# Dependency-free TensorE matmuls beside the closing loads, with one PSUM scratch tensor fewer for ScalarE and an added completion semaphore

A Trainium2 kernel in Tile, reviewed for correctness before it was run.

## The reference

~~~python
import numpy as np
def setup_inputs():
    batch, seq, dim = 32, 512, 1024
    return {
        "x": np.random.randn(batch, seq, dim).astype(np.float32),
        "divisor": float(dim),
    }
def reference(x: np.ndarray, divisor: float) -> np.ndarray:
    return (np.sum(x, axis=-1) / divisor).astype(np.float32)
import numpy as _np_drawn
_drawn = setup_inputs
def setup_inputs():
    _np_drawn.random.seed(247205658)
    return _drawn()
~~~

## The kernel before

This version passed the check below.

~~~python
from contextlib import ExitStack
import concourse.bass as bass
import concourse.tile as tile
from concourse import bass_utils, mybir
from concourse._compat import with_exitstack
F32 = mybir.dt.float32
ADD = mybir.AluOpType.add
COPY = mybir.ActivationFunctionType.Copy
AX = mybir.AxisListType.X
SP = mybir.EngineType.SP
def start_loads_at_once(nc):
    first, body = nc.main_func.blocks[0], nc.main_func.blocks[1]
    loads = []
    for i in body.instructions:
        if i.engine == SP:
            if type(i).__name__ != "InstDMACopy" or (i.sync_info and i.sync_info.on_wait):
                break
            loads.append(i)
    names = {i.name for i in loads}
    assert names
    body.instructions = [i for i in body.instructions if i.name not in names]
    at = next(
        k for k, i in enumerate(first.instructions) if i.engine == SP and type(i).__name__ == "InstDrain"
    )
    first.instructions = first.instructions[:at] + loads + first.instructions[at:]
@with_exitstack
def kernel_body(
    ctx: ExitStack,
    tc: tile.TileContext,
    x: bass.AP,
    divisor: float,
    out: bass.AP,
):
    nc = tc.nc
    nc.at_finalize(start_loads_at_once)
    xf = x.flatten_outer_dims()
    N, D = xf.shape
    P = nc.NUM_PARTITIONS
    scale = 1.0 / float(divisor)
    J = N // P
    assert J * P == N
    F, L = 15, 16
    M = J - F - L
    W = M + L
    x_first = bass.AP(tensor=x.tensor, offset=0, ap=[[F * D, P], [D, F], [1, D]])
    x_main = bass.AP(tensor=x.tensor, offset=P * F * D, ap=[[W * D, P], [D, M], [1, D]])
    x_last = bass.AP(tensor=x.tensor, offset=P * F * D + M * D, ap=[[W * D, P], [D, L], [1, D]])
    o_first = bass.AP(tensor=out.tensor, offset=0, ap=[[F, P], [1, F]])
    o_main = bass.AP(tensor=out.tensor, offset=P * F, ap=[[W, P], [1, M]])
    o_last = bass.AP(tensor=out.tensor, offset=P * F + M, ap=[[W, P], [1, L]])
    def room(name, *shape):
        return nc.alloc_sbuf_tensor(name, [P, *shape], F32).ap()
    base = -(-nc.sbuf_base // 32) * 32
    room("pad", -base % 1024 // 4)
    assert nc.sbuf_base % 1024 == 0
    c = 512
    bulk = [room(f"bulk{i}", r, D) for i, r in enumerate((16, 16, 16))]
    pa = room("pa", D + c)
    pb = room("pb", D - c + 16)[:, : D - c + 2]
    res0 = room("res0", F)
    res = room("res", M)
    fin = room("fin", L)
    junk = [nc.alloc_psum_tensor(f"junk{i}", [P, D], F32).ap() for i in range(4)]
    loads = []
    sems = {}
    def sem(name):
        sems[name] = nc.alloc_semaphore(name)
        return sems[name]
    in_bulk = [sem(f"in_bulk{i}") for i in range(3)]
    in_pa, in_pb = (sem(f"in_{n}") for n in ("pa", "pb"))
    out_first, out_main = sem("out_first"), sem("out_main")
    dve, act, pool = sem("by_dve"), sem("by_act"), sem("by_pool")
    done = sem("done")
    landed = nc.alloc_semaphore("landed")
    n = 0
    main = [(2, 0)] + [(16, 0)] * 5 + [(15, 4)]
    first = [(15, 6)]
    last = [(10, 4), (4, 1)]
    assert sum(r for r, _ in first) == F
    assert sum(r for r, _ in main) == M and sum(r for r, _ in last) == L - 2
    for part, src, dst, by in (
        (main, x_main, res, 1.0), (first, x_first, res0, 1.0), (last, x_last, fin, scale)
    ):
        j = 0
        for rows, on_act in part:
            t, s, slot = bulk[n % 3][:, :rows, :], in_bulk[n % 3], n
            n += 1
            loads.append((t, s, src[:, j : j + rows, :], on_act, dst[:, j : j + rows], by, slot))
            j += rows
    for t, s, src, *_ in loads[:3]:
        i = nc.sync.dma_start(out=t, in_=src).then_inc(s, 16)
        tc.no_tile_sem_insts.add(i.ins.name)
    tc.close()
    tc.compile()
    done_dve, done_act = {}, {}
    d = a = 0
    for k, (t, s, src, on_act, dst, by, slot) in enumerate(loads):
        rows = t.shape[1]
        d += 1 if by == 1.0 else rows - on_act
        a += on_act
        done_dve[k], done_act[k] = d, a
    arrived, seen = [], {}
    for t, s, *_ in loads:
        seen[s.num] = seen.get(s.num, 0) + 16
        arrived.append(seen[s.num])
    for k, (t, s, src, on_act, dst, by, slot) in enumerate(loads):
        if k < 3:
            continue
        if slot is not None:
            nc.sync.wait_ge(dve, done_dve[k - 3])
            if done_act[k - 3]:
                nc.sync.wait_ge(act, done_act[k - 3])
            nc.sync.wait_ge(s, arrived[k] - 16)
        nc.sync.dma_start(out=t, in_=src).then_inc(s, 16)
    x_two = bass.AP(tensor=x.tensor, offset=x_last.offset + (L - 2) * D, ap=[[W * D, P], [1, 2 * D]])
    nc.sync.dma_start(out=pa, in_=x_two[:, : D + c]).then_inc(in_pa, 16)
    nc.sync.dma_start(out=pb[:, : D - c], in_=x_two[:, D + c :]).then_inc(in_pb, 16)
    nc.sync.wait_ge(pool, 2)
    nc.sync.dma_start(out=o_main, in_=res).then_inc(out_main, 16)
    nc.sync.wait_ge(pool, 3)
    nc.sync.dma_start(out=o_first, in_=res0).then_inc(out_first, 16)
    nc.gpsimd.memset(pb[:, D - c :], 0.0).then_inc(pool)
    k = len(main) - 1
    nc.gpsimd.wait_ge(dve, done_dve[k])
    nc.gpsimd.wait_ge(act, done_act[k])
    nc.gpsimd.tensor_scalar_mul(out=res, in0=res, scalar1=scale).then_inc(pool)
    k += len(first)
    nc.gpsimd.wait_ge(act, done_act[k])
    nc.gpsimd.wait_ge(dve, done_dve[k])
    nc.gpsimd.tensor_scalar_mul(out=res0, in0=res0, scalar1=scale).then_inc(pool)
    a = 0
    def row_on_act(src, by, dst, count):
        if a >= len(junk):
            nc.scalar.wait_ge(act, a - len(junk) + 1)
        nc.scalar.activation(junk[a % len(junk)], src, COPY, scale=by, accum_out=dst).then_inc(count)
    for k, (t, s, src, on_act, dst, by, slot) in enumerate(loads):
        rows = t.shape[1]
        for r in range(rows - on_act, rows):
            if r == rows - on_act:
                nc.scalar.wait_ge(s, arrived[k])
            row_on_act(t[:, r, :], by, dst[:, r : r + 1], act)
            a += 1
    nc.scalar.wait_ge(in_pa, 16)
    row_on_act(pa[:, :D], scale, fin[:, L - 2 : L - 1], done)
    def both_halves(dst, src, by):
        h = src.shape[-1] // 2
        return nc.vector.tensor_tensor_reduce(
            out=src[:, :h], in0=src[:, :h], in1=src[:, h:], scale=by, scalar=0.0,
            op0=ADD, op1=ADD, accum_out=dst,
        )
    for k, (t, s, src, on_act, dst, by, slot) in enumerate(loads):
        m = t.shape[1] - on_act
        nc.vector.wait_ge(s, arrived[k])
        if by == 1.0:
            nc.vector.reduce_sum(out=dst[:, :m], in_=t[:, :m, :], axis=AX).then_inc(dve)
        else:
            for r in range(m):
                both_halves(dst[:, r : r + 1], t[:, r, :], by).then_inc(dve)
    nc.vector.wait_ge(in_pa, 16)
    nc.vector.wait_ge(pool, 1)
    both_halves(pb[:, D - c : D - c + 1], pa[:, D:], 1.0).then_inc(dve)
    d += 1
    nc.vector.wait_ge(in_pb, 16)
    nc.vector.wait_ge(dve, d)
    both_halves(fin[:, L - 1 :], pb, scale).then_inc(done)
    nc.sync.wait_ge(done, 2)
    nc.sync.dma_start(out=o_last, in_=fin).then_inc(landed, 16)
    for s in (out_first, out_main):
        nc.sync.wait_ge(s, 16)
    ids = [s.num for s in sems.values()]
    assert max(ids) - min(ids) + 1 == len(ids)
    nc.sync.sem_clear(range(min(ids), max(ids) + 1))
    nc.sync.wait_ge(landed, 16).then_inc(landed, -16)
_INS = ['x', 'divisor']
_OUTS = [((32, 512), 'float32')]
_NUMBERS = {'divisor': 1024.0}
def kernel(**inputs):
    import numpy as _np
    import concourse.bacc as _bacc
    import concourse.tile as _tile
    from concourse import mybir as _mybir
    from concourse.bass_utils import run_bass_kernel_spmd as _run
    nc = _bacc.Bacc("TRN2", target_bir_lowering=False, num_devices=1)
    arrays, args = {}, []
    for name in _INS:
        if name in _NUMBERS:
            args.append(_NUMBERS[name])
            continue
        a = _np.ascontiguousarray(inputs[name])
        if a.dtype.kind in "iu":
            a = a.astype(_np.int64)
        arrays[f"in_{name}_dram"] = a
        args.append(nc.dram_tensor(f"in_{name}_dram", a.shape, _mybir.dt.from_np(a.dtype), kind="ExternalInput").ap())
    for i, (shape, dtype) in enumerate(_OUTS):
        dt = _mybir.dt.from_np(_np.dtype(dtype))
        args.append(nc.dram_tensor(f"out_{i}_dram", shape, dt, kind="ExternalOutput").ap())
    with _tile.TileContext(nc) as tc:
        kernel_body(tc, *args)
    r = _run(nc, [arrays], core_ids=[0])
    got = tuple(r.results[0][f"out_{i}_dram"] for i in range(len(_OUTS)))
    return got[0]
~~~

## The change

The kernel averages rows of x by streaming them through three SBUF buffers and splitting the row sums between VectorE and ScalarE. The change gives TensorE some work near the end: four fp32 matmuls of a constant one when the second-to-last bulk load lands, and two more when `pa` lands, all into a scratch bank called `warm` that nobody reads. To make room in PSUM, ScalarE's rotating scratch goes from four tensors to three. A semaphore `pe` tells the sync engine that TensorE is finished before the semaphores are cleared for the next run.

~~~diff
--- before.py
+++ after.py
@@ -59,9 +59,10 @@
     pb = room("pb", D - c + 16)[:, : D - c + 2]
     res0 = room("res0", F)
     res = room("res", M)
     fin = room("fin", L)
-    junk = [nc.alloc_psum_tensor(f"junk{i}", [P, D], F32).ap() for i in range(4)]
+    junk = [nc.alloc_psum_tensor(f"junk{i}", [P, D], F32).ap() for i in range(3)]
+    warm = nc.alloc_psum_tensor("warm", [P, 512], F32).ap()
     loads = []
     sems = {}
     def sem(name):
         sems[name] = nc.alloc_semaphore(name)
@@ -69,9 +70,9 @@
     in_bulk = [sem(f"in_bulk{i}") for i in range(3)]
     in_pa, in_pb = (sem(f"in_{n}") for n in ("pa", "pb"))
     out_first, out_main = sem("out_first"), sem("out_main")
     dve, act, pool = sem("by_dve"), sem("by_act"), sem("by_pool")
-    done = sem("done")
+    done, pe = sem("done"), sem("by_pe")
     landed = nc.alloc_semaphore("landed")
     n = 0
     main = [(2, 0)] + [(16, 0)] * 5 + [(15, 4)]
     first = [(15, 6)]
@@ -141,8 +142,14 @@
             row_on_act(t[:, r, :], by, dst[:, r : r + 1], act)
             a += 1
     nc.scalar.wait_ge(in_pa, 16)
     row_on_act(pa[:, :D], scale, fin[:, L - 2 : L - 1], done)
+    one = nc.const_aps.tensor(1.0, (P, 512), F32)
+    for s, at, times in ((loads[-2][1], arrived[-2], 4), (in_pa, 16, 2)):
+        nc.tensor.wait_ge(s, at)
+        for _ in range(times):
+            i = nc.tensor.matmul(warm, lhsT=one[:, :P], rhs=one, start=True, stop=True)
+    i.then_inc(pe)
     def both_halves(dst, src, by):
         h = src.shape[-1] // 2
         return nc.vector.tensor_tensor_reduce(
             out=src[:, :h], in0=src[:, :h], in1=src[:, h:], scale=by, scalar=0.0,
@@ -164,10 +171,10 @@
     nc.vector.wait_ge(dve, d)
     both_halves(fin[:, L - 1 :], pb, scale).then_inc(done)
     nc.sync.wait_ge(done, 2)
     nc.sync.dma_start(out=o_last, in_=fin).then_inc(landed, 16)
-    for s in (out_first, out_main):
-        nc.sync.wait_ge(s, 16)
+    for s, at in ((out_first, 16), (out_main, 16), (pe, 1)):
+        nc.sync.wait_ge(s, at)
     ids = [s.num for s in sems.values()]
     assert max(ids) - min(ids) + 1 == len(ids)
     nc.sync.sem_clear(range(min(ids), max(ids) + 1))
     nc.sync.wait_ge(landed, 16).then_inc(landed, -16)
~~~

## The check

The check is the build for the chip, then a run in the instruction-level simulator with its race detector on. The run must end, and the outputs must be finite and agree with the reference within bounds. The ways it can end:

A. it passes
B. a data race: two accesses to the same memory (SBUF, PSUM or DRAM) that nothing orders, a PSUM bank conflict among them
C. a semaphore race: a wait that different increments can meet, or an increment or clear that is not ordered with a wait and can change what the wait sees
D. deadlock or hang: instructions wait on each other for ever, whether the build finds the cycle, the simulator stops, or the run times out
E. NaN or inf turns up in an output or on the way
F. wrong values: finite, but they differ from the reference by more than the check allows
G. a read of memory that was never written or still holds another tile's data, or an access out of bounds
H. the build refuses the kernel: no space, an operand or instruction that the hardware rules do not allow, or a check of the builder such as low-precision accumulation
I. the chip stops the program with an error

## The review, before the run

**PSUM space and banks.** Each `junk` is [128, 1024] fp32, which is 4 KiB per partition or two banks. Four of them filled all eight banks. Three take banks 0–5, and `warm` ([P, 512] fp32, 2 KiB) takes exactly one more, starting at 12288, so it is bank-aligned. ScalarE writes only `junk` and TensorE writes only `warm`, so no bank has two engines. A `start=True` matmul clears written-bits in its own bank only, and nothing reads either scratch.

**Reuse of `junk`.** `if a >= len(junk): nc.scalar.wait_ge(act, a - len(junk) + 1)` scales with the list. Activation `a` writes `junk[a % 3]`, last written by `a - 3`, and waits for `act >= a - 2`, meaning activations 0 to a-3 are complete. Activations that increment `act` number 4 + 6 + 4 + 1 = 15. The `pa` row runs with a = 15 and waits for 13, which is reachable. No wait needs a later increment.

**TensorE waits.** There are seven main loads, one first and two last, so indices run 0–9. `loads[-2]` is load 8 on `in_bulk[2]`, which also serves loads 2 and 5, so `arrived[-2]` is 48, its final value. Load 8 is issued only after `nc.sync.wait_ge(s, arrived[k] - 16)`, so 48 cannot be made of partial counts from overlapping DMAs. `in_pa` gets one DMA and ends at 16. Both loads are issued whatever TensorE does, so there is no cycle.

**Increment and clear.** After the nested loops `i` is the last of the six matmuls. `i.then_inc(pe)` increments once on its completion, and sync waits with `(pe, 1)`. Both TensorE waits precede that matmul in its queue, so `sem_clear` comes after every TensorE read of `in_bulk2` and `in_pa`. `pe` is made through `sem()` immediately after `done` and before `landed`, so it is in the cleared range and the contiguity assert should hold. ScalarE's and VectorE's waits are still covered by `done`, and GpSimd's by the `pool` waits.

**Operands.** `one` is a broadcast view of the built-in constant 1.0. It should be written in the preamble ahead of the opening barrier. The finalize hook moves only SP loads ahead of SP's drain and leaves the other engines' barrier alone. Shapes fit: lhsT [128, 128], rhs [128, 512], out [128, 512] fp32, with 512 columns in one bank. fp32 matmuls load their own weights. A zero free step is an ordinary access pattern. The products are 128, finite, and never reach an output.

**Names.** The loop rebinds `s`, `at` and `i`; `i.then_inc(pe)` uses the value the loop leaves, and every later use of `s` and `at` assigns them again. `row_on_act` reads `a`, which the new code does not touch.

**Numerics.** Row partition, scaling and output DMAs are unchanged.

**Least trusted place.** Six matmuls write `warm` with no wait on one another's completion, while this same kernel puts explicit waits between ScalarE's writes to one `junk`. A detector that treats TensorE like ScalarE would report write-after-write. The Trainium skill's PSUM page says matmuls start and complete in program order and PSUM writes land in issue order, and ordinary accumulation chains depend on that with no waits. By that program order, the order of these six matmuls should count as given. A smaller doubt is whether the constant's broadcast view is accepted as a stationary fp32 operand. No rule in the skill pages forbids it.

Chances: A 80%, B 7%, C 3%, D 2%, E 1%, F 1%, G 1%, H 4%, I 1%.

Forecast: A

## The result

The version passed the check. It also gave the right result on a Trainium2 chip.

## An earlier try

An earlier version of this change failed with a semaphore race:

~~~text
SemaphoreRace: SP (I-199) clears semaphore 102:in_bulk2 from 48 to 0 and is not ordered after PE (I-156)'s wait for it >= 48, which this update can make false again: on hardware the wait may pass before that, after it, or never.
~~~

From that version to this one:

~~~diff
--- before.py
+++ after.py
@@ -71,7 +71,7 @@
     in_pa, in_pb = (sem(f"in_{n}") for n in ("pa", "pb"))
     out_first, out_main = sem("out_first"), sem("out_main")
     dve, act, pool = sem("by_dve"), sem("by_act"), sem("by_pool")
-    done = sem("done")
+    done, pe = sem("done"), sem("by_pe")
     landed = nc.alloc_semaphore("landed")
     n = 0
     main = [(2, 0)] + [(16, 0)] * 5 + [(15, 4)]
@@ -144,9 +144,11 @@
     nc.scalar.wait_ge(in_pa, 16)
     row_on_act(pa[:, :D], scale, fin[:, L - 2 : L - 1], done)
     one = nc.const_aps.tensor(1.0, (P, 512), F32)
-    nc.tensor.wait_ge(loads[-2][1], arrived[-2])
-    for _ in range(6):
-        nc.tensor.matmul(warm, lhsT=one[:, :P], rhs=one, start=True, stop=True)
+    for s, at, times in ((loads[-2][1], arrived[-2], 4), (in_pa, 16, 2)):
+        nc.tensor.wait_ge(s, at)
+        for _ in range(times):
+            i = nc.tensor.matmul(warm, lhsT=one[:, :P], rhs=one, start=True, stop=True)
+    i.then_inc(pe)
     def both_halves(dst, src, by):
         h = src.shape[-1] // 2
         return nc.vector.tensor_tensor_reduce(
@@ -170,8 +172,8 @@
     both_halves(fin[:, L - 1 :], pb, scale).then_inc(done)
     nc.sync.wait_ge(done, 2)
     nc.sync.dma_start(out=o_last, in_=fin).then_inc(landed, 16)
-    for s in (out_first, out_main):
-        nc.sync.wait_ge(s, 16)
+    for s, at in ((out_first, 16), (out_main, 16), (pe, 1)):
+        nc.sync.wait_ge(s, at)
     ids = [s.num for s in sems.values()]
     assert max(ids) - min(ids) + 1 == len(ids)
     nc.sync.sem_clear(range(min(ids), max(ids) + 1))
~~~

## Which parts matter

Each of these was run through the same check:

- the change without its part at lines 145 to 145 (from `def both_halves(dst, src, by):`) of the kernel before: deadlocked ("DeadlockException: Deadlock detected! / simulate(): machine quiescent with 1 timeline(s) still parked — deadlock: /   core 0 I-193: parked on SemWait { wait: SyncWait { sync_type: semaphore, id: 111, ant_name: Some("by_pe"), wait_mode: sem_ge_imm, wait_value: Some(1), wait_reg: None }, receive_overhead_ns: 0 }")

## Why

The riskiest place is the new reader of semaphores that the kernel clears at its end. TensorE runs `nc.tensor.wait_ge(s, at)` twice, once on `in_bulk2` for 48 and once on `in_pa` for 16. The sync engine later runs `nc.sync.sem_clear(range(min(ids), max(ids) + 1))`, which covers both.

Nothing else in the kernel waits for TensorE, because no engine reads `warm`. The order therefore has to be built: `i.then_inc(pe)` on the last matmul, and `(pe, 1)` in the sync engine's closing loop. Both waits stand ahead of that matmul in TensorE's stream, so an increment of `pe` shows that both have passed.

The earlier try decides this. It had a TensorE wait on `in_bulk2` for 48 and no `pe`, and the tool reported that the clear "is not ordered after PE (I-156)'s wait for it >= 48". `done` orders the clear after ScalarE and VectorE, but says nothing of TensorE.

The run with the matmul part left out shows the other half of the pair. `i.then_inc(pe)` went with that part, while `(pe, 1)` stayed. In code order the missing increment stands first and the sync engine's wait stands after it. With no one left to raise `by_pe`, the sync engine stayed parked on id 111 for value 1.

The position and count of the increment matter too. After the nested loops `i` names the sixth matmul, so there is one increment, and it comes after both waits. Attached to the fourth matmul, it would leave the `in_pa` wait unordered with the clear, much as in the earlier try (not run). Placed inside the inner loop, it would raise `pe` six times while sync waits for 1, so later increments could land after the clear (not run).

The value 48 is sound. Load 8 goes to `in_bulk2` after loads 2 and 5, and it is issued only after `nc.sync.wait_ge(s, arrived[k] - 16)`, that is after 32. `in_pa` serves one DMA.

`pe` must also be cleared itself. `done, pe = sem("done"), sem("by_pe")` puts it in `sems`, before `landed`. Counting allocations from `in_bulk2` at 102 gives `by_pe` 111, as the deadlock text prints. The range is contiguous and `landed` stays outside. Made by `sem` after `landed`, it would have left a gap and tripped the assert (not run).

In PSUM, three `junk` tensors take six of eight banks and `warm` takes a seventh. Keeping four would need nine (not run). The reuse wait `a - len(junk) + 1` follows the list's length, so the activation at index 15 waits for 13 of the 15 increments.

The six matmuls overwrite `warm` with no wait on one another's completion; the one wait among them, on `in_pa`, is for a load. The pass shows that the detector accepts this. The Trainium skill's TensorE page says matmuls start and complete in program order, which also makes one increment on the last of them enough.

The evidence does not isolate the two differences from the earlier try, `pe` and the split of the matmuls into four and two; the tool message points to the first. It also does not show whether the matmuls serve any purpose, since no timing is given.

## On a chip

The version gave the right result on a Trainium2 chip, so what remains open is other runs and timing, for which nothing is shown. That one increment on the sixth matmul stands for all six rests on the in-order completion of matmuls given in the Trainium skill's TensorE page.

## The review in hindsight

The forecast was right. The step that decided it is "Both TensorE waits precede that matmul in its queue, so `sem_clear` comes after every TensorE read of `in_bulk2` and `in_pa`": it names the hazard that stopped the earlier try and closes it with the code that was added.

The review gave "least trusted place" to the unsynchronised writes to `warm`, which did no harm. Its argument there from matmul program order was a fair reason to let them pass. Its count for the `junk` wait and its placing of `pe` before `landed` also hold, and the printed ids 102 and 111 agree with the latter.

One point was left as an expectation: that the constant 1.0 "should be written in the preamble ahead of the opening barrier". No printed line shows it, and only the passing run supports it.

## What to carry to other kernels

When a change makes another engine wait on a semaphore that the kernel later clears, check that the clear is ordered after that wait, even if the engine's results are never read. Look for an increment that comes after the engine's last such wait, and for a wait on it before the clear. Add or remove the increment and its wait together: here the version without them was a semaphore race, and the run that kept only the wait deadlocked.
